# A change to a kernel

A Trainium2 kernel in raw Bass. Each change is traced through the code before it is run; then its result is given, and at the end why.

## The inputs

From the reference program:

~~~python
D_MODEL = 1024
BATCH = 1
SEQ = 256
DEPTH = 2
DEC_BATCH = 8
DEC_SEQ = 4
PAST_LEN = 2048
PAGE_SIZE = 128
N_MIXERS = 2
N_MLSTM_LAYERS = (DEPTH + 1) // 2
N_CMLP_LAYERS = DEPTH // 2
MLSTM_PROJ = 2
MLSTM_INNER = MLSTM_PROJ * D_MODEL
MLSTM_HEADS = 4
MLSTM_HEAD_DIM = MLSTM_INNER // MLSTM_HEADS
QKV_BLOCK = 4
N_QKV_BLOCKS = MLSTM_INNER // QKV_BLOCK
CONV_WIDTH = 4
MLSTM_CHUNK = 64
STAB_INIT = -1e30
CMLP_CHUNK = 128
CMLP_HIDDEN = 4 * D_MODEL
CMLP_HALF = CMLP_HIDDEN // 2
CMLP_GROUPS = 8
CMLP_GROUP_DIM = CMLP_HALF // CMLP_GROUPS
MOE_GROUPS = 4
MOE_EXPERTS_PER_GROUP = 8
MOE_TOP_GROUPS = 1
MOE_TOP_K = 2
MOE_HIDDEN = 512
kernel_name = 'mlstm_gmlp_hier_moe_decoder_step'
~~~

The reference program's inputs, by name, type and shape:

~~~text
x_prompt: float32 [1, 256, 1024]
x_sample: float32 [8, 4, 1024]
state_mlstm_C: float32 [1, 8, 4, 512, 512]
state_mlstm_n: float32 [1, 8, 4, 512]
state_mlstm_m: float32 [1, 8, 4]
state_mlstm_conv: float32 [1, 8, 3, 2048]
norm_mix: float32 [2, 1024]
norm_ffn: float32 [2, 1024]
norm_final: float32 [1024]
mlstm_w_up: float32 [1, 1024, 4096]
mlstm_conv_w: float32 [1, 4, 2048]
mlstm_conv_b: float32 [1, 2048]
mlstm_w_q: float32 [1, 512, 4, 4]
mlstm_w_k: float32 [1, 512, 4, 4]
mlstm_w_v: float32 [1, 512, 4, 4]
mlstm_w_ig: float32 [1, 6144, 4]
mlstm_b_ig: float32 [1, 4]
mlstm_w_fg: float32 [1, 6144, 4]
mlstm_b_fg: float32 [1, 4]
mlstm_skip: float32 [1, 2048]
mlstm_hn_w: float32 [1, 4, 512]
mlstm_w_down: float32 [1, 2048, 1024]
cmlp_w_in: float32 [1, 1024, 4096]
cmlp_b_in: float32 [1, 4096]
cmlp_ln_w: float32 [1, 2048]
cmlp_ln_b: float32 [1, 2048]
cmlp_w_s: float32 [1, 8, 128, 128]
cmlp_b_s: float32 [1, 8, 128]
cmlp_w_out: float32 [1, 2048, 1024]
cmlp_b_out: float32 [1, 1024]
moe_w_rg: float32 [2, 1024, 4]
moe_b_rg: float32 [2, 4]
moe_w_re: float32 [2, 4, 1024, 8]
moe_b_re: float32 [2, 4, 8]
moe_w_gate: float32 [2, 4, 8, 1024, 512]
moe_w_up: float32 [2, 4, 8, 1024, 512]
moe_w_down: float32 [2, 4, 8, 512, 1024]
~~~

## The kernel

This version passes the check below. Parts that the changes do not touch are left out, as marked.

~~~python
from contextlib import ExitStack
import concourse.bass as bass
from concourse import mybir
F32 = mybir.dt.float32
BF16 = mybir.dt.bfloat16
I32 = mybir.dt.int32
ALU = mybir.AluOpType
ACT = mybir.ActivationFunctionType
AX = mybir.AxisListType
P = 128
D = 1024
KD = D // P
# ... lines 13 to 15 left out
NS = NB * SB
NT = NPROMPT + NS
TOK = [(0, 128), (128, 128), (256, NS)]
INNER = 2048
KI = INNER // P
H = 4
DH = INNER // H
MH = DH // P
# ... lines 24 to 26 left out
G = 4
EPG = 8
# ... lines 29 to 45 left out
CG = 8
# ... lines 47 to 54 left out
def build(nc, A, O):
    with ExitStack() as ctx:
# ... lines 57 to 59 left out
        def s(name):
            if name not in sems:
                sems[name] = ctx.enter_context(nc.semaphore("s_" + name))
            return sems[name]
        def at(t, off, *dims):
            n = 1
            for d in dims:
                n *= d
            v = t[:, off:off + n]
            if len(dims) == 1:
                return v
            if len(dims) == 2:
                return v.rearrange("p (a b) -> p a b", b=dims[1])
            return v.rearrange("p (a b c) -> p a b c", b=dims[1], c=dims[2])
        B = [ctx.enter_context(nc.psum_tensor(f"bank{i}", [P, 512], F32)) for i in range(8)]
        xT = sb("xT", [P, KD, NT])
        hT = sb("hT", [P, KD, NT])
        ident = sb("ident", [P, P])
        ones = sb("ones", [P, P])
        beforeb = sb("beforeb", [P, P], BF16)
        onesb = sb("onesb", [P, P], BF16)
        gpk = sb("gpk", [P, 2, KD])
        bmask = sb("bmask", [P, 32])
        vecs = sb("vecs", [P, 192])
        wr = sb("wr", [P, 2, KD, 36])
        rbias = sb("rbias", [P, 2, 36])
        rows = sb("rows", [P, NT])
        small = sb("small", [P, 64])
        eps6, eps5 = small[:, 0:1], small[:, 1:2]
        rden = small[:, 2:5]
        dden = small[:, 5:8]
# ... lines 91 to 96 stand in the diff
        arena = sb("arena", [P, HIGH + 2 * NT])
        ring0 = WORK + 2 * PAGE
        ring = arena[:, ring0:ring0 + RING * PAGE].rearrange("p (s f) -> p s f", f=PAGE)
        pool10 = arena[:, WORK:HIGH].rearrange("p (s f) -> p s f", f=PAGE)
        after = ring0 + RING * PAGE
        scratch = arena[:, HIGH:HIGH + 2 * NT]
        stdv, rstd = scratch[:, 0:NT], scratch[:, NT:2 * NT]
        xms = at(scratch, 0, KI, NS)
        wif = at(arena, 14256, 48, 8)
# ... lines 106 to 123 left out
        xtok = at(arena, 9648, 3, D)
# ... lines 125 to 128 left out
        raw_vec = at(arena, after + 1536, 2, P)
# ... lines 130 to 149 left out
        qz = at(high, 10048, MH, NT)
        vtr = at(high, 10048, 2, NT)
        wqkv = at(high, 10048 + 576, 4, 48)
# ... lines 153 to 179 left out
        raw_ws = at(arena, 9216, CG, P)
        wsT = at(arena, 15360, CG, P)
        beside = HIGH - PAGE
        bsb = at(arena, beside, CG, P)
        wsS = at(arena, beside + 1024, CG, NS)
        rep = at(arena, beside + 1280, 32)
        mixt = at(arena, beside + 1312, NT)
        bnst = at(arena, beside + 1600, 3, 4 * 6)
# ... lines 188 to 193 stand in the diff
                    ("cmlp_b_out", 8), ("mlstm_skip", 16), ("mlstm_hn_w", 16), ("cmlp_b_in", 32)]
        c = 0
        for name, n in vec_rows:
            V[name] = c
            c += n
        def vec(name, k):
            return vecs[:, V[name] + k:V[name] + k + 1]
        NORM = [V["norm_mix"], V["norm_ffn"], V["norm_mix"] + 8, V["norm_ffn"] + 8, V["norm_final"]]
# ... lines 202 to 208 left out
        def page(key, j):
            return ring[:, place[key, j][0], :]
# ... lines 211 to 227 left out
        def _(sp):
            def load(key, j, src, dst=None):
                slot, _ = place[key, j]
                sp.dma_start(page(key, j) if dst is None else dst, src).then_inc(s(f"page_landed{slot}"), 16)
            w_up = A["mlstm_w_up"][0].rearrange("(k p) n -> p k n", p=P)
            w_dn = A["mlstm_w_down"][0].rearrange("(k p) n -> p k n", p=P)
            w_in = A["cmlp_w_in"][0].rearrange("(k p) n -> p k n", p=P)
            w_out = A["cmlp_w_out"][0].rearrange("(k p) n -> p k n", p=P)
            def k8(v):
                return v.rearrange("p (k n) -> p k n", k=KD)
            def k16(v):
                return v.rearrange("p (k n) -> p k n", k=KI)
            def load_state(q):
# ... lines 241 to 258 stand in the diff
            for q in range(6):
                sp.wait_ge(s("xm_mm"), 4 * (q // 2 + 2))
                load_state(q)
            for q in range(NB * H + 1):
                if q < NB * H:
                    sp.wait_ge(s("c_new"), MH * (q + 1))
                    sp.dma_start(state(O["C_s"], q), cview(q)).then_inc(s(f"c_stored{q % 2}"), 16)
                if q > 0:
                    r = q - 1
                    sp.wait_ge(s(f"c_stored{r % 2}"), 16 * (r // 2 + 1))
# ... lines 269 to 272 left out
            sp.wait_ge(s("num_mm"), 2 * H)
            for i in range(2):
                sp.wait_ge(s(f"cp_stored{i}"), 16 * 8)
            sp.wait_ge(s("cv_stored"), 32)
            load_z(3)
            for j in range(4):
                if j >= 2:
                    sp.wait_ge(s("z_mm"), 4 if j == 2 else 16)
                load("down", j, w_dn[:, :, 256 * j:256 * j + 256], k16(page("down", j)))
            def experts(L, base):
                gate = A["moe_w_gate"].rearrange("i g e (p k) f -> (i g e) p k f", p=P)
                up = A["moe_w_up"].rearrange("i g e (p k) f -> (i g e) p k f", p=P)
# ... lines 285 to 289 left out
                def load_page(n, turn, expert, first=False):
# ... lines 291 to 294 left out
                    if first and k == 0:
                        sp.wait_ge(s(before[slot][0]), before[slot][1])
                        if L == 1 and slot < 2:
                            sp.wait_ge(s("v_stored"), 16)
                        if L == 0 and slot < 2:
                            sp.wait_ge(s("np_stored"), 16 * H)
                        if L == 0 and slot == 9:
                            for j in range(2):
                                sp.wait_ge(s(f"n_stored{j}"), 32)
                    else:
                        sp.wait_ge(s("gu_mm" if i < 4 else "y_mm"), (base + turn) * 4 + (pair + 1))
                    src = (gate, gate, up, up, down, down)[n % 6]
# ... lines 307 to 311 left out
                sp.wait_ge(s("table"), L + 1)
# ... lines 313 to 318 left out
            for j in range(8):
                if j < 6:
                    sp.wait_ge(s("gu_mm" if j in (2, 3) else "y_mm"), last * 4 + (2 if j < 2 else 4))
                else:
                    sp.wait_ge(s("in_mm"), 4 * (j - 5))
                c = 512 * ((j + 4) % 8)
                load("in", j, w_in[:, :, c:c + 512], k8(page("in", j)))
                if j == 3:
                    sp.wait_ge(s("moe_add"), last * (2 * KD) + 2 * KD)
# ... lines 328 to 334 stand in the diff
                if j == 1:
                    sp.wait_ge(s("vtok_mm"), 12)
                    for n, name in enumerate(("cmlp_ln_w", "cmlp_ln_b")):
                        sp.dma_start(lnwb[:, n, :], A[name].to_broadcast([P, INNER])).then_inc(s("ln_landed"), 16)
# ... lines 339 to 345 stand in the diff
            sp.wait_ge(s("y_ready"), 6)
            sp.dma_start(O["y_s"].rearrange("b s n -> (b s) n"), ytok[0:NS, 2, :]).then_inc(s("y_stored"), 16)
            sp.wait_ge(s("y_stored"), 48)
            sp.wait_ge(s("np_stored"), 16 * H)
        @block.gpsimd
        def _(pool):
            chain = [0]
            def link(ins):
                chain[0] += 1
                ins.then_inc(s("pool_chain"), 1)
                pool.wait_ge(s("pool_chain"), chain[0])
# ... lines 357 to 362 stand in the diff
            link(pool.memset(bmask[:], 1.0))
            link(keep(bmask[:], [[-4, 32]], 0, 1))
            keep(bmask[:], [[4, 32]], 3, -1).then_inc(s("consts"), 1)
            link(pool.memset(beforeb[:], 1.0))
            keep(beforeb[:], [[1, P]], -1, -1).then_inc(s("consts"), 1)
            pool.memset(xe[:, :, 0:3], 0.0).then_inc(s("consts"), 1)
            link(pool.memset(small[:], 0.0))
            link(pool.memset(eps6, 1e-6))
# ... lines 371 to 378 stand in the diff
                    pool.tensor_tensor(
                        bd[:, n, :, :].rearrange("p m (n d) -> p m n d", d=4)[:, :, :, i],
                        wqkv[:, i, 16 * n:16 * n + 16].unsqueeze(2).to_broadcast([P, KI, 32]),
# ... lines 382 to 388 stand in the diff
                pool.dma_start(nrow[:, h, :], n_in[h]).then_inc(s(f"n_landed{h}"), 16)
# ... lines 390 to 397 left out
            for h in range(H):
                pool.wait_ge(s("e_ready"), 3 * (h + 1))
                keep(ew[:, 0:128], [[1, P]], 0, -1).then_inc(s("e_masked"), 1)
                keep(ew[:, 256:384], [[1, P]], 0, -1).then_inc(s("e_masked"), 1)
                es = ew[0:NS, 384:416].rearrange("p (b t) -> p b t", t=SB)
                link(keep(es, [[SB, NB], [1, SB]], 0, -1))
                keep(es, [[-SB, NB], [0, SB]], 0, 1).then_inc(s("e_masked"), 1)
# ... lines 405 to 418 left out
                      allow_small_or_imprecise_dtypes=True).then_inc(s("iota"), 1)
# ... lines 420 to 426 stand in the diff
        @block.scalar
        def _(act):
            def get(dst, src):
                act.dma_start(dst, src, allow_slow_non_contiguous=True).then_inc(s("raw_landed"), 16)
            for n, name in enumerate(("mlstm_w_q", "mlstm_w_k", "mlstm_w_v")):
                get(raw_qkv[16 * n:16 * n + 16], A[name][0].rearrange("(m n) c d -> m (n c d)", m=KI))
            for n, name in enumerate(("mlstm_w_ig", "mlstm_w_fg")):
                get(raw_if[0:48, n, :], A[name][0].rearrange("(t p) h -> t (p h)", p=P))
            get(raw_re[0:64], A["moe_w_re"].rearrange("i g (k p) e -> (i g k) (p e)", p=P))
            get(raw_rg[0:16], A["moe_w_rg"].rearrange("i (k p) g -> (i k) (p g)", p=P))
            get(raw_conv[0:24], A["state_mlstm_conv"][0].rearrange("b c n -> (b c) n"))
            get(nraw[0:32], A["state_mlstm_n"][0].rearrange("b h d -> (b h) d"))
# ... lines 439 to 452 stand in the diff
                    act.activation(xe[:, m, 3:XS], B[m % 4][:, 0:NPROMPT], ACT.Copy).then_inc(s("xm_out"), 1)
# ... lines 454 to 462 left out
                                   sample_view(ctmp[:, c % 2, :])[:, :, 0:4], ACT.Silu).then_inc(s("xc"), 1)
            for m in range(KI):
                act.wait_ge(s("qkv_mm"), m + 1)
                if m == 0:
                    act.wait_ge(s("raw_tr"), 5)
                act.activation(qT[:, m, :], B[m % 2][:, 0:NT], ACT.Copy).then_inc(s("q_out"), 1)
                if m >= 2:
# ... lines 470 to 476 stand in the diff
            act.wait_ge(s("gates_pe"), 1)
            act.activation(gt[0:4, 1, :], B[0][0:4, 0:NT], ACT.Identity, bias=gb[:, 0:1]).then_inc(s("gates_act"), 1)
            act.activation(gt[0:4, 2, :], B[1][0:4, 0:NT], ACT.Identity, bias=gb[:, 1:2]).then_inc(s("gates_act"), 1)
# ... lines 480 to 486 stand in the diff
                b = B[2][0:n, 128 * j:128 * j + 128]
                act.activation(tm[0:n, j, 0:4], b[:, 0:4], ACT.Copy).then_inc(s("tm"), 1)
                act.activation(tm[0:n, j, 4:8], b[:, 32:36], ACT.Exp, scale=-1.0).then_inc(s("tm"), 1)
# ... lines 490 to 492 left out
            for h in range(H):
# ... lines 494 to 502 left out
                act.activation(ew[0:NS, 384:416], B[0][0:NS, 256:288], ACT.Exp, scale=-1.0,
                               bias=tm[0:NS, 2, h:h + 1]).then_inc(s("e_ready"), 1)
# ... lines 505 to 543 left out
                act.activation(hhs[h][0:NS], B[4][0:NS, :], ACT.Copy, scale=rden[0:NS, 2:3]).then_inc(s("hh"), 1)
            for m in range(KI):
                act.wait_ge(s("z_mm"), m + 1)
                act.activation(zs[:, m, :], B[m % 4][:, 0:NT], ACT.Silu).then_inc(s("zs"), 1)
                if m == 3:
                    act.wait_ge(s("mv"), 12)
                    act.activation(mvsd, mvsd, ACT.Sqrt, bias=eps5).then_inc(s("hsd"), 1)
            def table_of(func):
                act.activation(small[0:1, 60:61], small[0:1, 61:62], func)
            def moe(L, base):
                for m in range(KD):
# ... lines 555 to 557 left out
                    act.activation(hT[:, m, :], xT[:, m, :], ACT.Square).then_inc(s("sq"), 1)
# ... lines 559 to 599 left out
            for k in range(KD):
                act.activation(sqx[:, k, :], xT[:, k, :], ACT.Square).then_inc(s("sq"), 1)
            norm(2)
            table_of(ACT.Gelu_apprx_tanh)
            for m in range(2 * KI):
                act.wait_ge(s("in_scaled"), m + 1)
                dst = vT[:, m, :] if m < KI else uT[:, m - KI, :]
                act.activation(dst, scaled[:, m % 2, :], ACT.Gelu_apprx_tanh,
                               bias=vec("cmlp_b_in", (m + KI) % (2 * KI))).then_inc(s("gelu"), 1)
                if m == KI + 3:
                    for j, (_, n) in enumerate(TOK):
                        act.wait_ge(s("mv"), 12 + j + 1)
                        act.activation(mvc[0:n, j, 1:2], mvc[0:n, j, 1:2], ACT.Sqrt, bias=eps5[0:n]) \
                            .then_inc(s("hsd"), 1)
            last = moe(1, last + 1)
            table_of(ACT.Sqrt)
# ... lines 616 to 650 stand in the diff
                ins.then_inc(s("raw_tr"), 1)
                for n in range(8):
                    ins = tr(B[4][:, 48 * n:48 * n + 48],
                             raw_if[0:48, n // 4, :].rearrange("t (p h) -> t p h", h=4)[:, :, n % 4], ident[0:48, 0:48])
                for i in range(MH):
                    ins = tr(B[4][:, 384 + 32 * i:416 + 32 * i], nraw[0:32, 128 * i:128 * i + 128], ident[0:32, 0:32])
                ins.then_inc(s("raw_tr"), 1)
                for e in range(8):
                    ins = tr(B[5][:, 64 * e:64 * e + 64], raw_re[0:64].rearrange("m (p e) -> m p e", e=8)[:, :, e],
                             ident[0:64, 0:64])
                ins.then_inc(s("raw_tr"), 1)
# ... lines 662 to 666 left out
                ins.then_inc(s("raw_tr"), 1)
# ... lines 668 to 684 left out
            def normed(n):
                return lambda k: pe.wait_ge(s("h_norm"), KD * (n // 2) + k + 1)
            def router_behind(L):
# ... lines 688 to 694 stand in the diff
                             skip_group_check=True)
                    if k == KD - 1:
# ... lines 697 to 700 left out
                    if m == KD - 1:
                        tile(m)
                return after
# ... lines 704 to 709 stand in the diff
                pe.wait_ge(s("v_out"), m + 1)
                for n, src in enumerate((qT[:, m, :], kT[:, m, :], vtr[:, m % 2, :])):
                    ins = mm(B[6][32 * n:32 * n + 8, 0:NT], wif[:, 16 * n + m, :], src,
# ... lines 713 to 768 left out
            tr(B[3][0:NB, 0:H], catA[0:4, NT:NT + 8], ident[0:4, 0:4]).then_inc(s("gates_pe"), 1)
            pe.wait_ge(s("tm"), 10)
            pe.wait_ge(s("masks"), 2)
            for h in range(H):
# ... lines 773 to 829 left out
                pe.wait_ge(s("qz"), 2 * h + 1)
# ... lines 831 to 848 left out
                pe.wait_ge(s("qz"), 2 * h + 2)
# ... lines 850 to 859 left out
            def hidden(m):
# ... lines 861 to 864 left out
                for j, (t0, n) in enumerate(TOK):
                    src = hhp[h][:, j, 128 * i:128 * i + 128] if j < 2 else hhs[h][0:NS, 128 * i:128 * i + 128]
                    ins = tr(B[4 + m % 2][:, t0:t0 + n], src, ident[0:n, 0:n])
                ins.then_inc(s("hn_tr"), 1)
            dense("z", 4, 4, 512, KD, lambda k: hT[:, k, :], "z_mm", lambda m: pe.wait_ge(s("zs"), m + 1),
                  after=lambda m: hidden(m - ZLAG) if m >= ZLAG else None)
            for m in range(KI - ZLAG, KI):
# ... lines 872 to 880 stand in the diff
                    ins = tr(B[6][0:t, 65 * j:65 * j + 65], lgT[0:65, t0:t0 + t], ident[0:65, 0:65])
                ins.then_inc(s("router_pe"), 1)
                for n in range(6):
                    c, j = divmod(n, 3)
                    t0, t = TOK[j]
# ... lines 886 to 892 stand in the diff
                    for i in range(j):
                        mm(B[7][:, 32 * j:32 * j + 32], onesb[:], Mb[:, i, :], start=(i == 0), stop=False)
                    mm(B[7][:, 32 * j:32 * j + 32], beforeb[0:t, :], Mb[0:t, j, :], start=(j == 0), stop=True)
                for j, (_, t) in enumerate(TOK):
                    ins = mm(B[7][:, 96:128], onesb[0:t, :], Mb[0:t, j, :], start=(j == 0), stop=(j == 2))
                ins.then_inc(s("router_pe"), 1)
                keep_busy(6, 9)
# ... lines 900 to 998 left out
            def behind(m):
                if m == 0:
                    pe.wait_ge(s("moe_add"), last * (2 * KD) + 2 * KD - 2)
                    for k in range(KD):
                        sum_squares(2, k)
# ... lines 1004 to 1010 stand in the diff
                if m == 27:
# ... lines 1012 to 1016 left out
            def v_by_token(m):
# ... lines 1018 to 1024 stand in the diff
                            ins.then_inc(s("ws_tr"), 1)
                    pe.wait_ge(s("ws_out"), 2)
                if m in (5, 9, 13, 17):
                    pe.wait_ge(s("gelu"), 4 * c + 4)
                    for j, (t0, t) in enumerate(TOK):
# ... lines 1030 to 1035 left out
            dense("in", 8, 4, 512, KD, lambda k: hT[:, k, :], "in_mm", lambda m: pe.wait_ge(s("in_scaled"), m + 1),
# ... lines 1037 to 1042 left out
            def final_rows(m, j):
                t0, t = TOK[j]
# ... lines 1045 to 1055 left out
            for j, (t0, t) in enumerate(TOK):
                ins = tr(B[6][0:t, 65 * j:65 * j + 65], lgT[0:65, t0:t0 + t], ident[0:65, 0:65])
            ins.then_inc(s("router_pe"), 1)
        @block.vector
        def _(dve):
            chain = [0]
            def link(ins):
                chain[0] += 1
# ... lines 1064 to 1075 stand in the diff
                    ins = copy(dst, src)
                ins.then_inc(s("raw_out"), 1)
# ... lines 1078 to 1095 stand in the diff
            dve.wait_ge(s("raw_out"), 5)
# ... lines 1097 to 1103 stand in the diff
            for m in range(KI):
                dve.wait_ge(s("xm_out"), 3 * m + 3)
# ... lines 1106 to 1109 left out
                for i in range(1, 4):
                    ins = stt(y, xe[:, m, i:i + W], vec("mlstm_conv_w", KI * i + m), y, ALU.mult, ALU.add)
# ... lines 1112 to 1132 left out
            tt(tmp, tmp, gf, ALU.max).then_inc(s("gates_dve"), 1)
            dve.wait_ge(s("gates_act"), 5)
            link(stt(lf, gf, 0.0, tmp, ALU.min, ALU.subtract))
            link(dve.tensor_tensor_scan(fs, ones4, lf, 0.0, ALU.mult, ALU.add))
            link(tt(a, gi, fs, ALU.subtract))
            link(copy(ap, a))
            link(tt(gt[0:4, 8, NPROMPT:NT:SB], gt[0:4, 7, NPROMPT:NT:SB], m0[:], ALU.max))
            Am = catA[:, 0:NT]
            link(dve.tensor_tensor_scan(Am, radd, ap, NEG, ALU.add, ALU.max))
# ... lines 1142 to 1148 stand in the diff
            link(copy(rows[0:4, :], a))
            link(tt(rows[32:36, :], fs, Am, ALU.add))
            link(ts(rows[96:100, 0:NPROMPT], gt[0:4, 7, 0:NPROMPT], catA[:, NPROMPT - 1:NPROMPT], None, ALU.subtract))
            tt(rows[96:100, NPROMPT:NT].rearrange(bs, s=SB), gt[0:4, 7, NPROMPT:NT].rearrange(bs, s=SB),
               Alast.unsqueeze(2).to_broadcast([4, NB, SB]), ALU.subtract).then_inc(s("gates_dve"), 1)
            for half in range(2):
                copy(spread[0:NS, half, :].rearrange("p (b c s) -> p b c s", b=4, c=8),
                     ident[0:NS, 16 * half:16 * half + 16].rearrange("p (b s) -> p b s", b=4).unsqueeze(2)
# ... lines 1157 to 1167 left out
            for h in range(H):
                dve.wait_ge(s("k_mm"), h + 1)
                if h > 0:
                    dve.wait_ge(s("num_mm"), 2 * h)
                for j, (_, n) in enumerate(TOK):
# ... lines 1173 to 1179 stand in the diff
                for i in range(MH):
                    ins = tt(qi[:, i], q[:, i], ib, ALU.mult)
                ins.then_inc(s("qz"), 1)
                if h == 0:
                    dve.wait_ge(s("cv_stored"), 32)
                def parts(n):
# ... lines 1186 to 1189 left out
                    stt(z, y, f[:, 0:1], B[SPREAD[n]][:, :], ALU.mult, ALU.add).then_inc(s("parts"), 1)
                    dve.wait_ge(s("parts"), 8 * h + 2 * n + 1)
                    link(copy(y, z))
                    stt(dst[:, n // 2, :], y, f[:, 1:2], z, ALU.mult, ALU.add).then_inc(s("parts"), 1)
                    dve.wait_ge(s("parts"), 8 * h + 2 * n + 2)
                def scores_and_normaliser():
# ... lines 1196 to 1201 left out
                    dve.wait_ge(s("qz"), 2 * h + 1)
# ... lines 1203 to 1206 left out
                    ins.then_inc(s("qz"), 1)
                def prompt_denominators():
# ... lines 1209 to 1213 left out
                    dve.reciprocal(rden[:, 0:2], dden[:, 0:2]).then_inc(s("rden"), 1)
                parts(0)
                parts(1)
                for b in range(NB):
                    for i in range(MH):
# ... lines 1219 to 1221 left out
                        stt(c, c, decb[:, h, b:b + 1], B[UPD[MH * b + i]][:, :], ALU.mult, ALU.add).then_inc(s("c_new"), 1)
# ... lines 1223 to 1235 left out
                dve.reciprocal(rden[0:NS, 2:3], dden[0:NS, 2:3]).then_inc(s("rden"), 1)
# ... lines 1237 to 1240 left out
            for h in range(H):
                for j, (_, n) in enumerate(TOK):
# ... lines 1243 to 1245 left out
                    copy(mvsd[0:n, c:c + 1], stdv[0:n, 2 * c + 1:2 * c + 2]).then_inc(s("mv"), 1)
# ... lines 1247 to 1253 left out
            for m in range(KI):
# ... lines 1255 to 1264 left out
                tt(xc[:, m, :], t, zs[:, m, :], ALU.mult).then_inc(s("y_mix"), 1)
            link(dve.memset(lgT[32:64], 0.0))
            for m in range(KD):
                dve.wait_ge(s("down_mm"), m + 1)
                tt(xT[:, m, :], xT[:, m, :], B[m % 4][:, 0:NT], ALU.add).then_inc(s("down_add"), 1)
            def moe(L, base):
# ... lines 1271 to 1301 left out
                dve.reciprocal(rs[0:NS, 2:3], B[6][0:NS, 194:195]).then_inc(s("rs"), 1)
# ... lines 1303 to 1323 left out
                tt(Mb, M0, M1, ALU.add).then_inc(s("router_dve"), 1)
                tt(lg, lt[:, :, 0:G], bc(gmax, G), ALU.subtract)
                tt(diff, t1, rmax, ALU.subtract).then_inc(s("router_dve"), 1)
# ... lines 1327 to 1354 left out
                tt(placew[:, 9:12], placew[:, 6:9], ediff, ALU.mult).then_inc(s("placew"), 1)
# ... lines 1356 to 1361 left out
                def product(q, j):
                    dve.wait_ge(s("sg"), q * 2 + (j + 1))
                    v = sg[64:P, j, :].rearrange("c (k p) -> c k p", k=MF)
                    tt(v, v, B[j][64:P, :].rearrange("c (p k) -> c k p", k=MF), ALU.mult).then_inc(s("hx"), 1)
# ... lines 1366 to 1378 left out
                def row_weights(buf, step):
# ... lines 1380 to 1385 left out
                    for c in range(2):
                        tt(wpair[:, buf, c, :], wpair[:, buf, c, :], wpart[:, c, :], ALU.add).then_inc(s("wpair"), 1)
                    ts(slotid, slotid, float(QUAD), None, ALU.add).then_inc(s("dve_quad"), 1)
                def add_outputs(q):
                    for m in range(KD):
                        dve.wait_ge(s("scatter_mm"), q * KD + (m + 1))
                        tt(xT[:, m, :], xT[:, m, :], B[SCATTER[m % 3]][:, 0:NT], ALU.add).then_inc(s("moe_add"), 1)
# ... lines 1393 to 1409 left out
                dve.wait_ge(s("gpk_landed"), 16)
# ... lines 1411 to 1418 left out
                last = base + last
# ... lines 1420 to 1426 stand in the diff
            link(dve.reciprocal(rstd, stdv))
            def in_scaled(m):
# ... lines 1429 to 1431 left out
                tt(scaled[:, m % 2, :], B[m % 4][:, 0:NT], rstd, ALU.mult).then_inc(s("in_scaled"), 1)
# ... lines 1433 to 1447 left out
            def layer_norm(j):
# ... lines 1449 to 1451 left out
                link(dve.reciprocal(mvc[0:n, j, 1:2], mvc[0:n, j, 1:2]))
                link(ts(vtk[0:n, j, :], vtk[0:n, j, :], mvc[0:n, j, 0:1], mvc[0:n, j, 1:2], ALU.subtract, ALU.mult))
                link(tt(vtk[0:n, j, :], vtk[0:n, j, :], lnwb[0:n, 0, :], ALU.mult))
                tt(vtk[0:n, j, :], vtk[0:n, j, :], lnwb[0:n, 1, :], ALU.add).then_inc(s("v_norm"), 1)
            def sample_weights():
                dve.wait_ge(s("ws_tr"), 3)
                tt(wsS[0:NS].rearrange("p g (b t) -> p g b t", t=SB),
# ... lines 1459 to 1465 stand in the diff
                dve.wait_ge(s("gelu"), KI + m + 1)
                link(tt(mixt[:, 0:256].rearrange("p (j t) -> p j t", j=2), B[4 + m % 4][:, 0:256].rearrange("p (j t) -> p j t", j=2),
                        bsb[:, g, :].unsqueeze(1).to_broadcast([P, 2, P]), ALU.add))
                link(tt(mixt[:, 256:NT].rearrange(bs, s=SB), B[4 + m % 4][:, 256:NT].rearrange(bs, s=SB),
                        bsb[:, g, 0:SB].unsqueeze(1).to_broadcast([P, NB, SB]), ALU.add))
                tt(uT[:, m, :], uT[:, m, :], mixt, ALU.mult).then_inc(s("mixed"), 1)
# ... lines 1472 to 1487 left out
            for m in range(KD):
                dve.wait_ge(s("out_mm"), m + 1)
                stt(xT[:, m, :], B[m % 4][:, 0:NT], vec("cmlp_b_out", m), xT[:, m, :], ALU.add, ALU.add) \
# ... lines 1491 to 1493 left out
            dve.reciprocal(rs[:, 0:2], B[6][:, 64:130:65])
# ... lines 1495 to 1501 stand in the diff
                stt(ytok[0:t, j, 512 * c:512 * c + 512], B[FINAL[j][c]][0:t, :], rs[0:t, j:j + 1],
                    gfinal[0:t, 512 * c:512 * c + 512], ALU.mult, ALU.mult).then_inc(s("y_ready"), 1)
def sample_view_all(xe, first=0):
    return xe[:, :, XS:XE].rearrange("p m (b x) -> p m b x", x=7)[:, :, :, first:first + 3]
_INS = ["x_prompt", "x_sample", "state_mlstm_C", "state_mlstm_n", "state_mlstm_m", "state_mlstm_conv",
        "norm_mix", "norm_ffn", "norm_final", "mlstm_w_up", "mlstm_conv_w", "mlstm_conv_b", "mlstm_w_q", "mlstm_w_k",
# ... lines 1508 to 1519 left out
    arrays, ins, outs = {}, {}, {}
# ... lines 1521 to 1523 left out
        ins[name] = nc.dram_tensor(f"in_{name}", a.shape, _mybir.dt.from_np(a.dtype), kind="ExternalInput").ap()
# ... lines 1525 to 1529 left out
~~~

## The check

Each version is built for the chip and then run in the instruction-level simulator with its race detector on. The run must end, and the outputs must be finite and agree with the reference within bounds. A version can fail by a data race, a semaphore race, a deadlock, NaN or inf, wrong values, a read of memory that it has not written, or a refusal by the build. The simulator fills memory that was never written with NaN and refuses most reads of bytes that still belong to an earlier tile. The race detector takes semaphore waits and drains, with what follows from them, as order. Queue order serves between TensorE's matmuls and transposes, except in the row-tile case below; on another engine it does not order a compute instruction's write after an earlier compute instruction's read, whatever the distance. It also counts as data races, when nothing orders them, two engines on one PSUM bank and 32-partition quadrant, reads included; two matmuls from different row tiles of one tiling mode into one bank and quadrant; and two Pool instructions in which different Q7 cores both read or both write the same 16 partitions, the cores being counted from each operand's start partition. A wait on an engine's compute instruction covers its earlier compute instructions. Most reads of SBUF or PSUM bytes last written under another tensor's name are refused, padding included.

## Change 1, to the kernel above

~~~diff
--- before.py
+++ after.py
@@ -91,6 +91,7 @@
         slotw = small[:, 8:20]
         mvsd = small[:, 20:32]
         gfold = small[:, 50:58]
+        xss, xstd, xrstd = small[:, 20:23], small[:, 23:26], small[:, 26:29]
         placew = small[:, 38:50]
         lnst = small[:, 32:38]
         table = sb("table", [1, 8], I32)
@@ -188,6 +189,7 @@
         mvc = at(arena, beside + 1672, 3, 2)
         scaled = at(arena, beside + 1680, 2, NT)
         sqx = at(arena, 0, KD, NT)
+        xsq = at(arena, 0, 3, D)
         ytok = at(arena, 0, 3, D)
         V = {}
         vec_rows = [("norm_mix", 16), ("norm_ffn", 16), ("norm_final", 8), ("mlstm_conv_w", 64), ("mlstm_conv_b", 16),
@@ -241,18 +243,21 @@
                 sp.dma_start(cview(q), state(A["state_mlstm_C"], q)).then_inc(s(f"c_landed{q % 6}"), 16)
             for j, (t0, n) in enumerate(TOK):
                 src = A["x_prompt"][0, t0:t0 + n, :] if j < 2 else A["x_sample"].rearrange("b s n -> (b s) n")
-                sp.dma_start(xtok[0:n, j, :], src).then_inc(s("x_landed"), 16)
-            sp.dma_start(gpk[:], A["norm_ffn"].rearrange("i (p k) -> p i k", k=KD)).then_inc(s("gpk_landed"), 16)
-            for name, n in vec_rows:
+                sp.dma_start(xtok[0:n, j, :], src).then_inc(s("x_landed" if j else "x_landed0"), 16)
+            def load_rows(name, n):
                 c0 = V[name]
                 half, r0 = (0, c0) if c0 < 128 else (1, c0 - 128)
                 a = A[name]
                 flat = a if len(a.shape) == 1 else a.rearrange({2: "a b -> (a b)", 3: "a b c -> (a b c)"}[len(a.shape)])
-                sp.dma_start(raw_vec[r0:r0 + n, half, :], flat.rearrange("(r p) -> r p", p=P)) \
-                    .then_inc(s("vec_landed"), 16)
+                return sp.dma_start(raw_vec[r0:r0 + n, half, :], flat.rearrange("(r p) -> r p", p=P))
+            load_rows(*vec_rows[0]).then_inc(s("gmix_landed"), 16)
+            load("up", 0, w_up[:, :, 0:512], k8(page("up", 0)))
+            for name, n in vec_rows[1:]:
+                load_rows(name, n).then_inc(s("vec_landed"), 16)
+            sp.dma_start(gpk[:], A["norm_ffn"].rearrange("i (p k) -> p i k", k=KD)).then_inc(s("gpk_landed"), 16)
             def load_z(j):
                 load("z", j, w_up[:, :, 2048 + 512 * j:2560 + 512 * j], k8(page("z", j)))
-            for j in range(3):
+            for j in range(1, 3):
                 load("up", j, w_up[:, :, 512 * j:512 * j + 512], k8(page("up", j)))
             sp.wait_ge(s("xm_mm"), 4)
             load("up", 3, w_up[:, :, 1536:2048], k8(page("up", 3)))
@@ -328,7 +333,7 @@
                     sp.dma_start(raw_ws, A["cmlp_w_s"][0].rearrange("g t s -> t g s")).then_inc(s("ws_landed"), 16)
                     sp.dma_start(bsb.rearrange("p g t -> p (g t)"),
                                  A["cmlp_b_s"].rearrange("o g t -> o (g t)").to_broadcast([P, CG * P])) \
-                        .then_inc(s("bs_landed"), 16)
+                        .then_inc(s("ws_landed"), 16)
             for j in range(4):
                 sp.wait_ge(s("in_mm"), 4 * (j + 3))
                 load("out", j, w_out[:, :, 256 * j:256 * j + 256], k16(page("out", j)))
@@ -339,7 +344,7 @@
             last = experts(1, last + 1)
             sp.wait_ge(s("gu_mm"), last * 4 + 3)
             sp.dma_start(gfinal, A["norm_final"].rearrange("(o d) -> o d", o=1).to_broadcast([P, D])) \
-                .then_inc(s("gf_landed"), 16)
+                .then_inc(s("gpk_landed"), 16)
             for j in range(2):
                 sp.wait_ge(s("y_ready"), 2 * j + 2)
                 sp.dma_start(O["y_p"][0, P * j:P * j + P, :], ytok[:, j, :]).then_inc(s("y_stored"), 16)
@@ -357,6 +362,7 @@
             def keep(t, pattern, base, mult, fill=0.0, op=ALU.is_ge):
                 return pool.affine_select(out=t, in_=t, compare_op=op, fill=fill, base=base,
                                           pattern=pattern, channel_multiplier=mult)
+            pool.memset(onesb[:], 1.0).then_inc(s("consts"), 1)
             link(pool.memset(ident[:], 0.0))
             keep(ident[:], [[-1, P]], 0, 1, 1.0, ALU.not_equal).then_inc(s("consts"), 1)
             pool.memset(ones[:], 1.0).then_inc(s("consts"), 1)
@@ -371,8 +377,7 @@
             pool.memset(eps5, 1e-5).then_inc(s("consts"), 1)
             pool.memset(rows[:], 0.0).then_inc(s("consts"), 1)
             pool.memset(gt[0:96, 0, :], 0.0).then_inc(s("consts"), 1)
-            pool.memset(onesb[:], 1.0).then_inc(s("consts"), 1)
-            pool.wait_ge(s("consts"), 3)
+            pool.wait_ge(s("consts"), 4)
             pool.wait_ge(s("raw_out"), 2)
             for n in range(3):
                 for i in range(4):
@@ -382,7 +387,7 @@
                         bmask[:].unsqueeze(1).to_broadcast([P, KI, 32]), ALU.mult).then_inc(s("bd"), 1)
             pool.wait_ge(s("gate_part"), KI)
             pool.wait_ge(s("bd"), 12)
-            pool.memset(qz, 0.0).then_inc(s("qz_zero"), 1)
+            pool.memset(qz, 0.0).then_inc(s("consts"), 1)
             n_in = A["state_mlstm_n"][0].rearrange("b h d -> h b d")
             n_out = O["n_s"][0].rearrange("b h d -> h b d")
             for h in range(2):
@@ -420,7 +425,7 @@
             pool.iota(place0[:, 0:1], [[1, 1]], base=0, channel_multiplier=1,
                       allow_small_or_imprecise_dtypes=True).then_inc(s("iota"), 1)
             pool.wait_ge(s("ws_out"), 2)
-            keep(wsT, [[0, CG], [1, P]], 0, -1).then_inc(s("ws_masked"), 1)
+            keep(wsT, [[0, CG], [1, P]], 0, -1).then_inc(s("consts"), 1)
             pool.wait_ge(s("v_norm"), 3)
             pool.dma_start(O["v_s"][0].rearrange("b s n -> (b s) n"), vtk[0:NS, 2, :]).then_inc(s("v_stored"), 16)
             pool.wait_ge(s("v_stored"), 16)
@@ -439,14 +444,19 @@
             get(m0[:], A["state_mlstm_m"][0].rearrange("b h -> h b"))
             get(gb[:, 0:1], A["mlstm_b_ig"].rearrange("o h -> h o"))
             get(gb[:, 1:2], A["mlstm_b_fg"].rearrange("o h -> h o"))
+            def norm(n):
+                act.wait_ge(s("ss"), n // 2)
+                act.activation(stdv, B[7][:, 0:NT], ACT.Sqrt, bias=eps6, scale=1.0 / D).then_inc(s("std"), 1)
+            act.wait_ge(s("consts"), 7)
+            act.activation(small[0:1, 60:61], small[0:1, 61:62], ACT.Sqrt)
+            for j, (_, n) in enumerate(TOK):
+                act.wait_ge(s("x_landed" if j else "x_landed0"), 32 if j else 16)
+                act.activation(xsq[0:n, j, :], xtok[0:n, j, :], ACT.Square, accum_out=xss[0:n, j:j + 1]).then_inc(s("xss"), 1)
+            act.wait_ge(s("xss"), 3)
+            act.activation(xstd, xss, ACT.Sqrt, bias=eps6, scale=1.0 / D).then_inc(s("std"), 1)
             for i in range(2):
                 get(rbias[:, i, 0:G], A["moe_b_rg"][i:i + 1].to_broadcast([P, G]))
                 get(rbias[:, i, G:36], A["moe_b_re"][i:i + 1].rearrange("o g e -> o (g e)").to_broadcast([P, NE]))
-            def norm(n):
-                act.wait_ge(s("ss"), n // 2 + 1)
-                act.activation(stdv, B[7][:, 0:NT], ACT.Sqrt, bias=eps6, scale=1.0 / D).then_inc(s("std"), 1)
-            act.wait_ge(s("consts"), 6)
-            norm(0)
             for m in range(KI + 1):
                 if m < KI:
                     act.wait_ge(s("xm_mm"), m + 1)
@@ -470,7 +480,7 @@
                     act.wait_ge(s("gate_part"), m - 1)
                 act.activation(vtr[:, m % 2, :], B[4 + m % 2][:, 0:NT], ACT.Copy).then_inc(s("v_out"), 1)
             act.wait_ge(s("gate_part"), KI)
-            act.wait_ge(s("consts"), 8)
+            act.wait_ge(s("consts"), 9)
             for n in range(3):
                 ins = act.activation(gt[32 * n:32 * n + 8, 0, :], B[6][32 * n:32 * n + 8, 0:NT], ACT.Copy)
             ins.then_inc(s("gates_act"), 1)
@@ -480,7 +490,7 @@
             act.wait_ge(s("gates_dve"), 1)
             act.activation(gt[0:4, 4, :], gt[0:4, 3, :], ACT.Exp, scale=-1.0).then_inc(s("gates_act"), 1)
             act.wait_ge(s("gates_act"), 4)
-            act.wait_ge(s("consts"), 2)
+            act.wait_ge(s("consts"), 3)
             act.activation(gt[0:4, 3, :], gt[0:4, 4, :], ACT.Ln, bias=ones[0:4, 0:1]).then_inc(s("gates_act"), 1)
             act.wait_ge(s("gates_pe"), 2)
             for j, (_, n) in enumerate(TOK):
@@ -616,35 +626,46 @@
             for k in range(KD):
                 act.wait_ge(s("moe_add"), last * (2 * KD) + (KD + k + 1))
                 act.activation(hT[:, k, :], xT[:, k, :], ACT.Square).then_inc(s("sq"), 1)
-            act.wait_ge(s("ss"), 3)
+            act.wait_ge(s("ss"), 2)
             act.activation(lgT[64:65, :], B[7][64:65, 0:NT], ACT.Sqrt, bias=eps6[64:65], scale=1.0 / D) \
                 .then_inc(s("lgT"), 1)
         @block.tensor
         def _(pe):
             mm, tr = pe.matmul, pe.transpose
             def sum_squares(n, k):
-                pe.wait_ge(s("sq"), KD * n + k + 1)
+                pe.wait_ge(s("sq"), KD * (n - 1) + k + 1)
                 ins = mm(B[7][:, 0:NT], ones[:], (hT, sqx)[n == 2][:, k, :], start=(k == 0), stop=(k == KD - 1),
                          skip_group_check=True)
                 if k == KD - 1:
                     ins.then_inc(s("ss"), 1)
+            def keep_busy(bank, n):
+                for _ in range(n):
+                    mm(B[bank][:, :], onesb[:], onesb[:, 0:1].to_broadcast([P, 512]), start=True, stop=True)
             pe.wait_ge(s("consts"), 1)
-            pe.wait_ge(s("x_landed"), 48)
+            keep_busy(7, 18)
+            pe.wait_ge(s("consts"), 2)
+            pe.wait_ge(s("x_landed0"), 16)
+            pe.wait_ge(s("x_landed"), 32)
             for k in range(KD):
                 if k >= 2:
                     pe.wait_ge(s("xT"), k - 1)
                 for j, (t0, n) in enumerate(TOK):
                     ins = tr(B[k % 2][:, t0:t0 + n], xtok[0:n, j, 128 * k:128 * k + 128], ident[0:n, 0:n])
                 ins.then_inc(s("x_tr"), 1)
-            pe.wait_ge(s("vec_landed"), 16 * len(vec_rows))
-            tr(B[2][:, 0:128], raw_vec[:, 0, :], ident[:])
-            tr(B[2][:, 128:192], raw_vec[0:64, 1, :], ident[0:64, 0:64]).then_inc(s("raw_tr"), 1)
-            pe.wait_ge(s("consts"), 2)
-            for k in range(KD):
-                sum_squares(0, k)
+                if k == 2:
+                    pe.wait_ge(s("gmix_landed"), 16)
+                    tr(B[2][:, 0:16], raw_vec[0:16, 0, :], ident[0:16, 0:16])
+                if k == 4:
+                    pe.wait_ge(s("xrstd"), 1)
+                    for j, (t0, n) in enumerate(TOK):
+                        ins = mm(B[3][:, t0:t0 + n], xrstd[0:n, j:j + 1].to_broadcast([n, P]), ident[0:n, 0:n],
+                                 start=True, stop=True)
+                    ins.then_inc(s("raw_tr"), 1)
             def small_weights():
                 pe.wait_ge(s("raw_landed"), 16 * (3 + 2 + 4 + 3 + 4))
-                pe.wait_ge(s("std"), 1)
+                pe.wait_ge(s("vec_landed"), 16 * (len(vec_rows) - 1))
+                tr(B[7][:, 192:320], raw_vec[:, 0, :], ident[:])
+                tr(B[7][:, 320:384], raw_vec[0:64, 1, :], ident[0:64, 0:64])
                 for i in range(4):
                     ins = tr(B[7][:, 48 * i:48 * i + 48], raw_qkv[0:48].rearrange("m (p d) -> m p d", d=4)[:, :, i],
                              ident[0:48, 0:48])
@@ -688,7 +709,7 @@
                 def tile(k):
                     if k == 0:
                         pe.wait_ge(s("raw_out"), 6)
-                    pe.wait_ge(s("sq"), KD * (1 + 2 * L) + k + 1)
+                    pe.wait_ge(s("sq"), KD * (2 * L) + k + 1)
                     mm(B[7][0:36, 0:NT], wr[:, L, k, :], xT[:, k, :], start=(k == 0), stop=(k == KD - 1),
                        skip_group_check=True)
                     ins = mm(B[7][64:P, 0:NT], ones[:, 0:64], hT[:, k, :], start=(k == 0), stop=(k == KD - 1),
@@ -704,6 +725,7 @@
             dense("up", 4, 4, 512, KD, lambda k: hT[:, k, :], "xm_mm", lambda m: pe.wait_ge(s("xm_out"), 3 * m + 3),
                   first=normed(0), after=lambda m: small_weights() if m == 0 else None)
             pe.wait_ge(s("raw_out"), 5)
+            pe.wait_ge(s("consts"), 3)
             def gate_part(m):
                 pe.wait_ge(s("q_out"), m + 1)
                 pe.wait_ge(s("k_out"), m + 1)
@@ -872,9 +894,6 @@
                 hidden(m)
             dense("down", 4, 2, 256, KI, lambda k: xc[:, k, :], "down_mm", lambda m: pe.wait_ge(s("down_add"), m + 1),
                   first=lambda k: pe.wait_ge(s("y_mix"), k + 1), after=router_behind(0))
-            def keep_busy(bank, n):
-                for _ in range(n):
-                    mm(B[bank][:, :], onesb[:], onesb[:, 0:1].to_broadcast([P, 512]), start=True, stop=True)
             def moe(L, base):
                 pe.wait_ge(s("lgT"), 2 * L + 2)
                 for j, (t0, t) in enumerate(TOK):
@@ -886,7 +905,6 @@
                     for i in range(4):
                         ins = tr(B[n][0:t, 128 * i:128 * i + 128], xT[:, 4 * c + i, t0:t0 + t], ident[:])
                     ins.then_inc(s("xt_tr"), 1)
-                pe.wait_ge(s("consts"), 9)
                 keep_busy(7, 13)
                 pe.wait_ge(s("router_dve"), 2 * L + 1)
                 for j, (_, t) in enumerate(TOK):
@@ -1004,7 +1022,7 @@
                 v_by_token(m)
                 if m == 24:
                     pe.wait_ge(s("vtk"), 12)
-                    pe.wait_ge(s("ws_masked"), 1)
+                    pe.wait_ge(s("consts"), 11)
                     pe.wait_ge(s("masks"), 3)
                     mm(B[4][0:NS, 0:CG * SB], rep[0:4, :], wsT[0:4, :, 0:SB], start=True, stop=True) \
                         .then_inc(s("ws_tr"), 1)
@@ -1018,7 +1036,7 @@
                 c = (m - 5) // 4
                 if m == 5:
                     pe.wait_ge(s("std"), 2)
-                    pe.wait_ge(s("ws_landed"), 16)
+                    pe.wait_ge(s("ws_landed"), 32)
                     for g in range(CG):
                         ins = tr(B[4 + g // 4][:, 128 * (g % 4):128 * (g % 4) + 128], raw_ws[:, g, :], ident[:])
                         if g % 4 == 3:
@@ -1064,12 +1082,6 @@
                 ins.then_inc(s("dve_chain"), 1)
                 dve.wait_ge(s("dve_chain"), chain[0])
             tt, ts, stt, copy = dve.tensor_tensor, dve.tensor_scalar, dve.scalar_tensor_tensor, dve.tensor_copy
-            def norm(n):
-                dve.wait_ge(s("std"), n // 2 + 1)
-                link(dve.reciprocal(rstd, stdv))
-                for k in range(KD):
-                    stt(hT[:, k, :], xT[:, k, :], vecs[:, NORM[n] + k:NORM[n] + k + 1], rstd, ALU.mult, ALU.mult) \
-                        .then_inc(s("h_norm"), 1)
             def raw_copies(n, copies):
                 dve.wait_ge(s("raw_tr"), n)
                 for dst, src in copies:
@@ -1078,18 +1090,22 @@
             for k in range(KD):
                 dve.wait_ge(s("x_tr"), k + 1)
                 copy(xT[:, k, :], B[k % 2][:, 0:NT]).then_inc(s("xT"), 1)
-                dve.wait_ge(s("xT"), k + 1)
-                tt(hT[:, k, :], xT[:, k, :], xT[:, k, :], ALU.mult).then_inc(s("sq"), 1)
-            raw_copies(1, [(vecs[:], B[2][:, 0:192])])
+                if k == 3:
+                    dve.wait_ge(s("std"), 1)
+                    dve.reciprocal(xrstd, xstd).then_inc(s("xrstd"), 1)
+            raw_copies(1, [(vecs[:, 0:16], B[2][:, 0:16])])
             dve.wait_ge(s("raw_out"), 1)
-            norm(0)
-            raw_copies(2, [(wqkv, B[7][:, 0:192].rearrange("p (i m) -> p i m", i=4))])
+            dve.wait_ge(s("xT"), KD)
+            for k in range(KD):
+                stt(hT[:, k, :], xT[:, k, :], vecs[:, NORM[0] + k:NORM[0] + k + 1], B[3][:, 0:NT], ALU.mult, ALU.mult) \
+                    .then_inc(s("h_norm"), 1)
+            raw_copies(2, [(vecs[:, 16:192], B[7][:, 208:384]), (wqkv, B[7][:, 0:192].rearrange("p (i m) -> p i m", i=4))])
             raw_copies(3, [(wif[:].rearrange("p t n -> p n t"), B[4][:, 0:384].rearrange("p (n t) -> p n t", n=8)),
                            (nT[:], B[4][:, 384:512].rearrange("p (i r) -> p i r", i=MH))])
             raw_copies(4, [(wr[:, i, :, G + EPG * g:G + EPG * g + EPG],
                             B[5][:, :].rearrange("p (e r k) -> p r k e", e=8, r=8)[:, 4 * i + g, :, :])
                            for i in range(2) for g in range(G)])
-            dve.wait_ge(s("consts"), 5)
+            dve.wait_ge(s("consts"), 6)
             raw_copies(5, [(wr[:, i, :, 0:G], B[6][:, 0:64].rearrange("p (g i k) -> p i k g", g=4, i=2)[:, i, :, :])
                            for i in range(2)] +
                        [(sample_view_all(xe), B[6][:, 64:448].rearrange("p (m b c) -> p m b c", m=KI, b=NB))])
@@ -1097,7 +1113,7 @@
             wrk = wr[:].rearrange("p i k e -> p (i k) e")
             tt(wrk, wrk, vecs[:, V["norm_ffn"]:V["norm_ffn"] + 2 * KD].unsqueeze(2).to_broadcast([P, 2 * KD, 36]),
                ALU.mult).then_inc(s("raw_out"), 1)
-            dve.wait_ge(s("consts"), 6)
+            dve.wait_ge(s("consts"), 7)
             dve.tensor_reduce(gfold, ident[:, 0:96].rearrange("p (g c) -> p c g", g=3)[:, 0:8, :], AX.X, ALU.add) \
                 .then_inc(s("masks"), 1)
             W = XE - 3
@@ -1142,7 +1158,7 @@
             bs = "p (b s) -> p b s"
             Amb = catA[:, NPROMPT:NT].rearrange(bs, s=SB)
             Alast = catA[:, NPROMPT + 3:NT:SB]
-            dve.wait_ge(s("consts"), 7)
+            dve.wait_ge(s("consts"), 8)
             link(tt(catA[:, NT:NT + 8], m0[:], Alast, ALU.subtract))
             link(tt(catA[:, NT + 8:NT + 8 + NS].rearrange(bs, s=SB), m0[:].unsqueeze(2).to_broadcast([4, NB, SB]), Amb,
                     ALU.subtract))
@@ -1173,7 +1189,7 @@
                     ts(wk[0:n, j, :], B[1 + j][0:n, :], tm[0:n, j, 8 + h:9 + h], KSCALE, ALU.mult, ALU.mult) \
                         .then_inc(s("wk"), 1)
                 dve.wait_ge(s("bc_exp"), 2 * h + 2)
-                dve.wait_ge(s("qz_zero"), 1)
+                dve.wait_ge(s("consts"), 10)
                 qi = qz[:, :, :].rearrange("p i (b x) -> p i b x", x=36)[:, :, :, 0:SB]
                 q = qT[:, MH * h:MH * h + MH, NPROMPT:NT].rearrange("p i (b s) -> p i b s", s=SB)
                 ib = ibc[:, h, :].rearrange(bs, s=SB)
@@ -1420,7 +1436,7 @@
                 add_outputs(last * 2 + 1)
                 return last
             last = moe(0, 0)
-            dve.wait_ge(s("consts"), 1)
+            dve.wait_ge(s("consts"), 2)
             copy(rep[0:4, :].rearrange("p (b s) -> p b s", s=SB), ident[0:4, 0:4].unsqueeze(1).to_broadcast([4, NB, SB])) \
                 .then_inc(s("masks"), 1)
             dve.wait_ge(s("std"), 2)
@@ -1459,7 +1475,7 @@
                    B[4][0:NS, 0:CG * SB].rearrange("p (g t) -> p g t", t=SB).unsqueeze(2).to_broadcast([NS, CG, NB, SB]),
                    bmask[0:NS, 0:NB].unsqueeze(1).unsqueeze(3).to_broadcast([NS, CG, NB, SB]), ALU.mult) \
                     .then_inc(s("masks"), 1)
-                dve.wait_ge(s("bs_landed"), 16)
+                dve.wait_ge(s("ws_landed"), 32)
             def mixed(m):
                 g = m // 2
                 dve.wait_ge(s("mix_mm"), m + 1)
@@ -1495,7 +1511,7 @@
             dve.reciprocal(rs[0:NS, 2:3], B[6][0:NS, 194:195]).then_inc(s("rs"), 1)
             dve.wait_ge(s("rs"), 3)
             dve.wait_ge(s("x_tr"), KD + 1)
-            dve.wait_ge(s("gf_landed"), 16)
+            dve.wait_ge(s("gpk_landed"), 32)
             for n in range(6):
                 j, c = divmod(n, 2)
                 t = TOK[j][1]
~~~

### Trace

1. The diff in order.
- Names: `xss, xstd, xrstd` = `small` columns 20:29 (inside `mvsd`, 20:32); `xsq` = arena words 0:3072.
- SP: `x_landed` splits into `x_landed0` (16) and `x_landed` (32); norm_mix rows go on `gmix_landed`; "up" page 0 moves earlier; `gpk` moves later.
- SP: `bsb` counts on `ws_landed`, `gfinal` on `gpk_landed`.
- Pool: the `onesb` memset moves first; `qz_zero` and `ws_masked` become `consts`.
- ACT: three Squares with `accum_out` and a Sqrt of `xss` replace `norm(0)`; the `rbias` loads come after them; `consts` and `ss` numbers shift.
- PE: `keep_busy(7, 18)` at the start, a 16-row transpose in B[2], a broadcast of `xrstd` into B[3], the `raw_vec` transposes moved to B[7][:, 192:384]; `sq` thresholds fall by 8.
- DVE: squares and `norm` are removed, `reciprocal(xrstd, xstd)` is added, `hT` is formed from B[3], `vecs` is filled in two parts.

2. `consts`. New order of increments: onesb 1, ident 2, ones 3, bmask 4, beforeb 5, xe 6, eps5 7, rows 8, gt 9, qz 10, wsT 11. All come from Pool's compute instructions, and a wait covers that engine's earlier compute instructions.
- The waits match: PE 1 for `onesb`, 2 for `ident`, 3 for `ones`; Pool 4 for `bmask`; DVE 6 for xe, 7, 8 for `rows`, 10 for `qz`; ACT 7 for eps, 9 for `gt`, 3 for `ones`; PE 11 for `wsT`.
- Question: the removed `pe.wait_ge(s("consts"), 9)` also covered `beforeb`, which the MoE matmuls read. Is that order lost? PE waits `raw_out` 5, and DVE reaches `raw_out` 5 only after `consts` 6, which covers `beforeb` at 5. Closed.

3. Can `consts` stall? Pool's `qz` memset waits `gate_part` KI and `bd` 12. The printed waits ahead of it need at most 9, and DVE's wait for 10 is later, in the head loop. The eleventh increment needs `ws_out` 2, and PE waits for it at m == 24, long after the m == 5 transposes feeding `ws_out`. No cycle.

4. New statistics on ACT. `act.wait_ge(s("consts"), 7)` orders `memset(small)`, `eps6` and `eps5` before the writes. Square j=0 waits `x_landed0` 16; j=1 and j=2 wait `x_landed` 32, the full sum of two DMAs.
- For j=2 only 32 partitions of `xss` column 2 are written, while the Sqrt reads all 128. The other 96 hold zeros from `memset(small)`, so the result is sqrt(1e-6), finite. `act.wait_ge(s("xss"), 3)` orders the accumulators before the Sqrt.

5. Does the early loop hang? PE k=0 and 1 run; k=2 waits `xT` 1 and then `gmix_landed`; k=3 waits `xT` 2; k=4 waits `xT` 3, transposes, increments `x_tr` to 5, then waits `xrstd` 1. DVE at k=3 needs `x_tr` 4, already given, then `std` 1 from ACT, which needs only Pool and DMAs. DVE then issues the reciprocal. k=7 needs `xT` 6, which DVE reaches from `x_tr` 6. It ends.
- The gmix DMA is issued with no wait before it.

6. B[3] broadcast. `xrstd[0:n, j:j+1].to_broadcast([n, P])` is stationary, K=n and M=128; the moving `ident[0:n, 0:n]` gives out[p, t] = xrstd[t, j]. The three column ranges 0:128, 128:256 and 256:288 each use start and stop. A later start clears bits, not data (the Trainium skill's PSUM page), and nothing accumulates there, so the ranges survive. All begin at partition 0, so the row position is 0.
- `raw_tr` 1 is raised after this, so it covers the B[2] transpose also. DVE's `stt` has one PSUM input, B[3], which is legal.

7. Bank reuse. When does "up" overwrite B[0] to B[3]? `h_norm` 1 follows DVE's waits for `raw_out` 1 (B[2] read) and `xT` 8 (B[0] and B[1] read). During m=0, PE waits up to `h_norm` 8, so all B[3] reads are over before m=3. Closed. B[7] holds `keep_busy` output that nobody reads; the removed `std` wait in `small_weights` protected ACT's old B[7] read, which is gone.

8. `vecs` in two parts. norm_mix is rows 0:16 of half 0. B[7][:, 192:320] holds vector columns 0:128 and 320:384 holds 128:192; so `B[7][:, 208:384]` is columns 16:192, 176 wide on both sides. PE waits `vec_landed` for len − 1 DMAs and has already waited for gmix. Is `raw_vec` overwritten first? `kT` later takes those bytes, and DVE writes it only behind `qkv_mm`, while the transposes run after m=0 and before `raw_tr` 2. DVE waits `raw_out` 5 before its `norm_ffn` and convolution reads. Closed.

9. `sq` and `ss`. The 8 DVE increments are gone. MoE 0 gives 1..8, and `tile` waits k+1. Norm 2 gives 9..16, and `sum_squares(2)` waits 8+k+1. MoE 1 gives 17..24, and `tile` at L=1 waits 16+k+1. The final gives 25..32, matching KD·(4−1)+k+1. `ss` loses one, so ACT's 3 becomes 2 and `norm(2)` waits 1. `std` still reaches 1 and then 2.

10. Merged DMA semaphores. `ws_landed` is read at 32 only, by PE and DVE, so both DMAs are complete at either wait.
- `gpk_landed`: can `gfinal` help meet DVE's wait for 16 inside `moe`? `gfinal` is issued after `gu_mm` last·4+3 in layer 1. The layer 0 wait is long past, and it already proved `gpk` landed. The lines between the layer 1 wait and the matmuls are left out; nothing printed places an increment before that wait. The 32 wait covers both.

11. Aliasing. `mvsd` overwrites `xss`..`xrstd` in the head phase, after PE's read (`raw_tr` 1 is waited by DVE) and ACT's (`std` 1). `xsq` ends at 3072, below `xtok` at 9648.
- Question: does `xsq` hit `xe`, whose zeros Pool wrote before `consts` 6? If it did, the convolution's padding would hold squares. The definition of `xe` is among left-out lines, so this cannot be settled; the printed lines show no overlap. Later writers are ordered by `xss` 3 or `std` 1, so a race there is excluded.

12. Moved ACT loads. The four `rbias` DMAs now follow the Sqrt, and `raw_landed` 256 still counts all 16 `get` calls. PE waits for it after m=0, and ACT needs nothing from PE before issuing them. No cycle.

13. Weighing. Every printed count, bank and alias closes. The riskiest new access is the B[3] broadcast read by DVE, closed by `raw_tr` 1 and PE's `h_norm` 8. The remaining doubt is `xsq` against the unseen placement of `xe`, which would give wrong values. The forecast is a pass.

Verdict before the run: it passes the check (chance of passing: 73 in 100).

### Result

The version passed the check. It also gave the right result on a Trainium2 chip.

## Why change 1 passed

A near version failed with a data race:

~~~text
PsumBankConflict: PSUM bank conflict (core 0): DVE READ(bank7) and the earlier PE WRITE(bank7) both use PSUM bank 7, partitions 0-31, and nothing orders them: the earlier instruction is PE instruction #60 and engine DVE is only synchronized with PE instructions through #56.
Prior Instruction I-1687 :  PE Matmult out=[dt.float32@bank7_set+144:[[512, 128], [1, 48]]] in=[dt.float32@ident_set:[[128, 48], [1, 48]], dt.float32@arena_set+42795:[[50536, 48], [4, 128]]] start_tensor_calc=True stop_tensor_calc=True is_transpose=True tile_size=(64, 128) tile_position=(0, 0)  update:S[s_raw_tr]++1
[cut]
~~~

From that version to this one (the hunks that bear on the fault; 4 others are left out):

~~~diff
--- before.py
+++ after.py
@@ -666,5 +666,5 @@
                 pe.wait_ge(s("vec_landed"), 16 * (len(vec_rows) - 1))
                 tr(B[7][:, 192:320], raw_vec[:, 0, :], ident[:])
-                tr(B[7][:, 320:384], raw_vec[0:64, 1, :], ident[0:64, 0:64]).then_inc(s("raw_tr"), 1)
+                tr(B[7][:, 320:384], raw_vec[0:64, 1, :], ident[0:64, 0:64])
                 for i in range(4):
                     ins = tr(B[7][:, 48 * i:48 * i + 48], raw_qkv[0:48].rearrange("m (p d) -> m p d", d=4)[:, :, i],
@@ -1100,16 +1100,15 @@
                 stt(hT[:, k, :], xT[:, k, :], vecs[:, NORM[0] + k:NORM[0] + k + 1], B[3][:, 0:NT], ALU.mult, ALU.mult) \
                     .then_inc(s("h_norm"), 1)
-            raw_copies(2, [(vecs[:, 16:192], B[7][:, 208:384])])
-            raw_copies(3, [(wqkv, B[7][:, 0:192].rearrange("p (i m) -> p i m", i=4))])
-            raw_copies(4, [(wif[:].rearrange("p t n -> p n t"), B[4][:, 0:384].rearrange("p (n t) -> p n t", n=8)),
+            raw_copies(2, [(vecs[:, 16:192], B[7][:, 208:384]), (wqkv, B[7][:, 0:192].rearrange("p (i m) -> p i m", i=4))])
+            raw_copies(3, [(wif[:].rearrange("p t n -> p n t"), B[4][:, 0:384].rearrange("p (n t) -> p n t", n=8)),
                            (nT[:], B[4][:, 384:512].rearrange("p (i r) -> p i r", i=MH))])
-            raw_copies(5, [(wr[:, i, :, G + EPG * g:G + EPG * g + EPG],
+            raw_copies(4, [(wr[:, i, :, G + EPG * g:G + EPG * g + EPG],
                             B[5][:, :].rearrange("p (e r k) -> p r k e", e=8, r=8)[:, 4 * i + g, :, :])
                            for i in range(2) for g in range(G)])
             dve.wait_ge(s("consts"), 6)
-            raw_copies(6, [(wr[:, i, :, 0:G], B[6][:, 0:64].rearrange("p (g i k) -> p i k g", g=4, i=2)[:, i, :, :])
+            raw_copies(5, [(wr[:, i, :, 0:G], B[6][:, 0:64].rearrange("p (g i k) -> p i k g", g=4, i=2)[:, i, :, :])
                            for i in range(2)] +
                        [(sample_view_all(xe), B[6][:, 64:448].rearrange("p (m b c) -> p m b c", m=KI, b=NB))])
-            dve.wait_ge(s("raw_out"), 6)
+            dve.wait_ge(s("raw_out"), 5)
             wrk = wr[:].rearrange("p i k e -> p (i k) e")
             tt(wrk, wrk, vecs[:, V["norm_ffn"]:V["norm_ffn"] + 2 * KD].unsqueeze(2).to_broadcast([P, 2 * KD, 36]),
~~~

The tightest place is bank 7 in `small_weights`. PE now puts the vector rows into `B[7][:, 192:384]` and the q/k/v weights into `B[7][:, 0:192]`, and DVE reads both ranges. The passing version gives no increment after `tr(B[7][:, 320:384], ...)`. The only one follows the last of the four 48-column transposes, and a single `raw_copies(2, ...)` takes both copies after it. DVE therefore touches bank 7 only when PE's writes there are finished.

The near version ended the vector transposes with `.then_inc(s("raw_tr"), 1)` and read `B[7][:, 208:384]` on that count. PE went on writing `B[7][:, 48 * i:48 * i + 48]`. The message shows this: the PE instruction at `bank7_set+144` is #60, the fourth of those transposes, and it updates `s_raw_tr`; DVE is ordered only through #56, which by that count is the transpose into 320:384. The printed text does not name the DVE read, but it is that `vecs` copy: the near version's other copy out of bank 7, `raw_copies(3, ...)`, waits for the count that #60 itself raises.

The columns are disjoint. The deciding rule is that PSUM order goes by bank and quadrant, as the message states and the Trainium skill's PSUM page says; that page records wrong data on the chip from such a collision. The near version on a chip: not run.

The trace in hindsight. The forecast was right. The recount agrees: `consts` 1 to 11, `sq` bases 0, 8, 16 and 24, sixteen `get` calls for 256, 176 columns on both sides of the `vecs` copy.

The deciding risk was only half met. Step 8 checked the width and the lifetime of `raw_vec`, and step 7 only cleared earlier users of bank 7. Neither asked whether DVE could read the vector columns while PE still wrote the weight columns; step 13 ranked B[3] instead.

Step 11 rested on the left-out definition of `xe`, and step 10 on left-out lines of `moe`. The passing run settles both doubts for this version.

To carry over. When a PE result moves into a PSUM bank that PE goes on filling, check that the other engine's wait covers PE's last write to that bank and quadrant, or that PE's later writes there wait for that engine's access, even where the columns are disjoint.
